# A change to a kernel

A Trainium2 kernel in Tile for eight cores. Each change is traced through the code before it is run; then its result is given, and at the end why.

## The inputs

From the reference program:

~~~python
D_MODEL = 1024
BATCH = 1
SEQ = 1024
DEPTH = 1
DEC_BATCH = 1
DEC_SEQ = 256
PAST_LEN = 128
N_META = 16
ATTN_WIDTH = 512
HYENA_WIDTH = D_MODEL - ATTN_WIDTH
N_HEADS = 4
QK_NOPE = 128
QK_ROPE = 64
V_HEAD = ATTN_WIDTH // N_HEADS
Q_LORA = 256
KV_LORA = 128
ROPE_BASE = 10000.0
Q_BLOCK = 128
HYENA_ORDER = 2
SHORT_CONV = 3
FILTER_EMB = 33
FILTER_BANDS = (FILTER_EMB - 1) // 2
FILTER_HIDDEN = 64
N_FILTERS = HYENA_ORDER * 2 * HYENA_WIDTH
DECAY_TARGET = 1e-2
FAST_DECAY_PCT = 0.3
SLOW_DECAY_PCT = 1.5
D_FF = 4 * D_MODEL
NORM_EPS = 1e-6
IN_COLS = Q_LORA + KV_LORA + QK_ROPE + (HYENA_ORDER + 1) * HYENA_WIDTH
kernel_name = "hymba_mla_hyena_encoder"
~~~

## The kernel

This version passes the check below. Parts that the changes do not touch are left out, as marked.

~~~python
import numpy as np
from concourse import mybir
import concourse.bass as bass
from concourse.replica_groups import get_cc_xor_peer_info
F32, BF, F16 = mybir.dt.float32, mybir.dt.bfloat16, mybir.dt.float16
ACT = mybir.ActivationFunctionType
OP = mybir.AluOpType
AX = mybir.AxisListType
GROUP = [list(range(8))]
EPS = 1e-6
LP, LS = 1040, 272
TP, NTP, TS, NTS = 106, 5, 72, 2
WP, WS = TP * NTP, TS * NTS
HC = WP // 2
CU = WP + 2 + WS + 2
# ... lines 16 to 161 stand in the diff
            if all(o + n <= o2 or o2 + m2 <= o or b < a2 or b2 < a for o2, m2, a2, b2 in placed):
# ... lines 163 to 168 stand in the diff
    return {"x_prompt": (None, every, None), "x_sample": (None, every, None), "hy_bias": (None, None, every)}
def _dft(L, T, nt, rows):
    W, H = T * nt, L // 2
    i = np.arange(W)[:, None].astype(np.float64)
    j = np.arange(W)[None, :].astype(np.float64)
    ce = np.cos(2 * np.pi * i * j / L)
    se = np.sin(2 * np.pi * i * j / L)
    co = np.cos(np.pi * (2 * j + 1) * i / L)
    so = np.sin(np.pi * (2 * j + 1) * i / L)
    ci = np.cos(np.pi * (2 * i + 1) * j / L)
# ... lines 179 to 194 left out
def _tables():
# ... lines 196 to 199 left out
    tv = np.zeros((128, 21), np.float32)
    for L, T, nt, o in ((LP, TP, NTP, 0), (LS, TS, NTS, 5)):
# ... lines 202 to 212 left out
    rope = np.zeros((8, 128, 176), np.float32)
# ... lines 214 to 217 left out
        rope[r] = np.concatenate([c, c, -s, s], 0)
    q = np.arange(128)
    pats = np.concatenate([(q[:, None] % m == q[None, :] % m) for m in (64, 32)], 1).astype(np.float32)
    return feats, tv, mats, rope, pats
def kernel(tc, ins, outs):
    nc = tc.nc
    feats_np, tv_np, mats_np, rope_np, pats_np = _tables()
    d_dp = nc.inline_tensor(_dft(LP, TP, NTP, 112), name="dft_p")
    d_ds = nc.inline_tensor(np.ascontiguousarray(_dft(LS, TS, NTS, 80).transpose(1, 0, 2, 3)), name="dft_s")
    d_feats = nc.inline_tensor(feats_np, name="feats_c")
    d_tv = nc.inline_tensor(tv_np, name="tv_c")
    d_mats = nc.inline_tensor(mats_np, name="mats_c")
    d_rope = nc.inline_tensor(rope_np, name="rope_c")
    d_pats = nc.inline_tensor(pats_np, name="pats_c")
    sync, act, dve, pool, pe = nc.sync, nc.scalar, nc.vector, nc.gpsimd, nc.tensor
    def mm(out, lhsT, rhs, start=True, stop=True, skip=False):
        return pe.matmul(out, lhsT, rhs, start=start, stop=stop, skip_group_check=skip)
    from contextlib import ExitStack
    es = ExitStack()
    with es:
        es.enter_context(nc.allow_non_contiguous_dma(reason="strips"))
        es.enter_context(nc.allow_low_precision(reason="16-bit operands"))
        es.enter_context(tc.manual_schedule(engines={mybir.EngineType.PE, mybir.EngineType.Activation, mybir.EngineType.DVE, mybir.EngineType.Pool, mybir.EngineType.SP}))
        cst = es.enter_context(tc.sbuf_pool(name="cst", bufs=1))
# ... lines 242 to 247 left out
        offs = _plan()
        made = {}
        def TL(shape, dt, name, first=True):
            if name in made:
                return made[name]
            n = (2 if dt != F32 else 4) * int(np.prod(shape[1:]))
            assert n <= SIZES[name][0], (name, n)
            made[name] = big.tile(shape, dt, name=name, tag=name, offset=offs[name])
            return made[name]
        def bank():
            return ps1.tile([128, 512], F32, name="bk", tag="bk")
# ... lines 259 to 262 left out
        def after(inst, other):
            tc.add_manual_dep(inst.ins, other.ins.name, SYNC_DEP, reason="load order")
        def bulk(out, in_, gate=None):
            i_ = sync.dma_start(out=out, in_=in_)
            if len(chain) >= 3:
                after(i_, chain[-3])
            if gate is not None:
                after(i_, gate)
            chain.append(i_)
            return i_
        mats = cst.tile([128, 512], F16, name="mats")
        I16, NI16, FM, DUP = (mats[:, 128 * i:128 * (i + 1)] for i in range(4))
# ... lines 275 to 278 left out
        xo1 = TL([128, 1024], BF, name="xo1")
        xo2 = TL([48, 1024], BF, name="xo2")
        vecF = TL([3, 128], BF, name="vecF")
        vecA = TL([8, 128], BF, name="vecA")
        vecK = TL([3, 128], BF, name="vecK")
        vecB = TL([11, 128], BF, name="vecB")
        vecC = TL([32, 128], BF, name="vecC")
        tv = TL([128, 21], F32, name="tv")
        ft = TL([33, 2, WP + WS], F16, name="ft")
        fw1 = TL([33, 64], BF, name="fw1")
        fw2 = TL([128, 128], BF, name="fw2")
        fw3 = TL([128, 4, 64], BF, name="fw3")
        dcr = TL([1, 4, 64], BF, name="dcr")
        wc = TL([128, 8, 512], BF, name="wc")
        rope = TL([128, 176], F32, name="rope")
        wu = TL([128, 8, 3, 64], BF, name="wu")
        vrow = {}
        def rows(q, tile_, base, lst):
            rowi = 0
            for nm, n in lst:
                q.dma_start(out=tile_[rowi:rowi + n, :], in_=ins[nm][0].rearrange("(k p) -> k p", p=128))
                vrow[nm] = base + rowi
                rowi += n
        sync.dma_start(out=xo1[:], in_=ins["x_prompt"][0, :, :])
        act.dma_start(out=mats[:], in_=d_mats[:, :])
        rows(act, vecA, 0, (("pre_mix_g", 8),))
# ... lines 305 to 328 stand in the diff
        cw = ins["conv_w"][0].rearrange("j (g c) -> j g c", g=3)
        vrow["conv"] = 11
        sync.dma_start(out=vecB[0:9, 0:64], in_=ins["conv_w"][0].rearrange("j (g c) -> (j g) c", g=3)[:, bass.ds(pid * 64, 64)])
        for j in range(3):
# ... lines 333 to 338 stand in the diff
            b_ = bank()
            mm(b_[:, 0:n], src[:, :], I16[0:n, 0:n])
            dve.tensor_copy(dst, b_[:, 0:n])
        def V(nm, i=0, n=1):
            return vt[:, vrow[nm] + i:vrow[nm] + i + n]
        def warm(n):
            b_ = bank()
            for _ in range(n):
                mm(b_[:, :], ones[:, 0:128], ones[:, :])
        def colnorm(dst, sq_parts, n, dim):
# ... lines 349 to 352 left out
            act.activation(ms[:, 0:n], b_[:, 0:n], ACT.Ln, scale=1.0 / dim, bias=epsT[:, 0:1])
            act.activation(dst, ms[:, 0:n], ACT.Exp, scale=-0.5)
        def rstd(dst, src, P, dim):
            ms = rot.tile([128, 1], F32, name="ms")
            act.activation(ms[0:P, :], src, ACT.Ln, scale=1.0 / dim, bias=epsT[0:P, 0:1])
            act.activation(dst, ms[0:P, :], ACT.Exp, scale=-0.5)
        def adv(gen, n=1):
            for _ in range(n):
                if next(gen, gen) is gen:
# ... lines 362 to 368 stand in the diff
        def run_streams():
            ready = {}
            need = {}
            while streams:
                best = None
                for g_ in streams:
                    nd = need.get(id(g_))
                    if nd is not None and nd not in flags:
                        continue
                    r = max(ready.get(id(g_), 0.0), flags.get(nd, 0.0) if nd is not None else 0.0)
# ... lines 379 to 383 left out
                r, g_ = best
                if r > clock["pe"]:
                    gap = r - clock["pe"]
                    if gap > 0.8:
                        warm(int((gap - 0.4) / 0.27))
                    clock["pe"] = r
                need.pop(id(g_), None)
                out = next(g_, None)
                if out is None:
                    streams.remove(g_)
                    continue
# ... lines 395 to 400 stand in the diff
                    clock[eng] = max(clock[eng], end) + d
                    end = clock[eng] + 0.1
                ready[id(g_)] = end + 0.1
                if len(out) > 2 and out[2]:
                    flags[out[2]] = end + 0.1
        TABLES = "natural_log_exp_and_others"
        act.preload_act_table_set(TABLES)
        scr = cst.tile([128, 8, 8], BF, name="scr")
# ... lines 409 to 430 stand in the diff
                b = bank()
                for k in range(4):
# ... lines 433 to 518 stand in the diff
        for k in range(0, 8, 2):
# ... lines 520 to 533 stand in the diff
        gmS, glS = TL([128, 256], BF, name="gmS"), TL([128, 256], BF, name="glS")
# ... lines 535 to 582 stand in the diff
            sd = TL([T, 2, 2, nt, 2, 64], F16, name="sd%d" % L)
            cb = TL([T, 4, nt, 2, 64], F16, name="cb%d" % L)
            for ab in range(2):
                f_, g_ = tq[:, ab, :, :, 0, :], tq[:, ab, :, :, 1, :]
                eng.tensor_tensor(sd[:, 0, ab], f_, g_, OP.add)
                eng.tensor_tensor(sd[:, 1, ab], f_, g_, OP.subtract)
            fl = lambda a: a.rearrange("p i o c -> p (i o c)")
            for ty in range(2):
# ... lines 591 to 597 stand in the diff
            yield "need", "cb%d" % L
            cb = cbs[L]
            nch = 2 if W > 512 else 1
            cw_ = W // nch
            for ri in range(2):
                t = get(nch)
                for c in range(nch):
                    for i in range(nt):
                        mm(t[0:64, c, 0:cw_], cb[:, 2 * ri, i, o_, :], D[0:T, ri, i, c * cw_:(c + 1) * cw_], start=i == 0, stop=i == nt - 1)
                        mm(t[64:128, c, 0:cw_], cb[:, 2 * ri + 1, i, o_, :], D[0:T, 2 + ri, i, c * cw_:(c + 1) * cw_], start=i == 0, stop=i == nt - 1)
                act.mul(K[:, o_, ri, :].rearrange("p (c w) -> p c w", c=nch), t[:, 0:nch, 0:cw_], 1.0 / L)
                pool.tensor_scalar(K[0:64, o_, ri, 0:1], K[0:64, o_, ri, 0:1], 0.5, None, OP.mult)
                busy("act", 0.65 if nch == 2 else 0.35)
                yield 0.27 * nt if nch == 2 else 0.15, (), ("K%s%d" % ("p" if nch == 2 else "s", o_) if ri else None)
        qa = TL([128, 4, 160], F16, name="qa")
        qr = TL([128, 4, 160], F16, name="qr")
        def queries():
            wqr = TL([128, 2, 4, 128], BF, name="wqr")
# ... lines 616 to 619 left out
            wukT = TL([128, 4, 128], F16, name="wukT")
# ... lines 621 to 624 left out
            qn = TL([128, 4, 160], F16, name="qn")
            qt = TL([128, 4, 160], F16, name="qt")
# ... lines 627 to 647 left out
            for c in range(2):
                b = bank()
                mm(b[:, 0:320], DUP, qt[:, 2 * c:2 * c + 2, :])
                act.copy(qr[:, 2 * c:2 * c + 2, :].rearrange("p h t -> p (h t)"), b[:, 0:320])
            yield 0.4, (("act", 1.0),), "q"
        U = TL([128, 3, CU], F16, name="U")
        Z = TL([128, 3, CU], F16, name="Z")
        pool.memset(Z[:, :, 0:1], 0.0)
        pool.memset(Z[:, :, CU - 1:CU], 0.0)
        def uproj(g):
            t = dbl()
            for c in range(2):
                w_ = 266
                for k in range(8):
                    a0 = c * w_
                    mm(t[0:64, c, 0:w_], wu[:, k, g, :], aT[:, k, a0:a0 + w_], start=k == 0, stop=k == 7)
                    b0 = 1042 - c * w_
                    mm(t[64:128, c, 0:w_], wu[:, k, g, :], aT[:, k, b0:b0 - w_:-1], start=k == 0, stop=k == 7)
            act.copy(U[:, g, 0:532].rearrange("p (c w) -> p c w", c=2), t[:, :, 0:266])
            yield 2.2, (("act", 0.7),)
            b = bank()
            for k in range(8):
                mm(b[0:64, 0:146], wu[:, k, g, :], aT[:, k, SB_:SB_ + 146], start=k == 0, stop=k == 7)
                b0 = SB_ + 274
                mm(b[64:128, 0:146], wu[:, k, g, :], aT[:, k, b0:b0 - 146:-1], start=k == 0, stop=k == 7)
            dve.tensor_copy(U[:, g, 532:678], b[:, 0:146])
            yield 0.6, (("dve", 0.3),)
            t = dbl()
            for c in range(2):
                for j in range(3):
                    mm(t[:, c, 0:265], dgc[:, 3 * j + g, :], U[:, g, 265 * c + j:265 * c + j + 265], start=j == 0, stop=j == 2)
            dve.tensor_copy(Z[:, g, 1:1 + WP].rearrange("p (c w) -> p c w", c=2), t[:, :, 0:265])
            pool.memset(Z[64:128, g, 1:2], 0.0)
            yield 0.85, (("dve", 0.7),), "zp%d" % g
            b = bank()
            for j in range(3):
                mm(b[:, 0:WS], dgc[:, 3 * j + g, :], U[:, g, SOFF + j:SOFF + j + WS], start=j == 0, stop=j == 2)
            dve.tensor_copy(Z[:, g, SOFF + 1:SOFF + 1 + WS], b[:, 0:WS])
            pool.memset(Z[64:128, g, SOFF + 1:SOFF + 2], 0.0)
            yield 0.25, (("dve", 0.3),), "zs%d" % g
        def hyena(T, nt, W, D, K, base, sfx):
# ... lines 689 to 693 left out
            for o_ in range(2):
                gate = Z[:, o_, base:base + W]
# ... lines 696 to 758 left out
            P, L = (128, LP) if nch == 2 else (32, LS)
            hsd = hsds[sfx]
            b = bank()
            for S in range(8):
                t0 = 16 + P * S
                c0 = t0 if S < 4 else W - 1 - L + t0
# ... lines 765 to 770 left out
        mx = TL([128, 8, 160], F16, name="mx")
        mixb = {}
        def attention():
# ... lines 774 to 846 left out
            qas = TL([128, 4, 32], F16, name="qas")
            qrs = TL([128, 4, 32], F16, name="qrs")
# ... lines 849 to 856 left out
            Ps = TL([128, 272], F16, name="Ps")
# ... lines 858 to 864 left out
            cx = TL([128, 4, 128], F16, name="cx")
# ... lines 866 to 874 left out
            PTs = TL([128, 3, 128], F16, name="PTs")
# ... lines 876 to 878 left out
            oS = TL([128, 4, 160], F32, name="oS")
# ... lines 880 to 887 left out
            cxs = TL([128, 128], F16, name="cxs")
# ... lines 889 to 894 left out
            sqo = TL([128, 4, 160], BF, name="sqo")
            act.activation(sqo[:], oS[:], ACT.Square)
            yield 0.15, (("dve", 0.3), ("act", 0.7))
            ro = TL([128, 160], F32, name="ro")
            colnorm(ro[:], [sqo[:, h, :] for h in range(4)], 160, 512)
            for h in range(4):
                dve.scalar_tensor_tensor(mx[:, h, :], oS[:, h, :], V("attn_out_g", h), ro[:], OP.mult, OP.mult)
            yield 0.4, (("act", 0.6), ("dve", 1.2)), "mx"
        def mixhalf():
            yield "need", "mx"
            for nm, P, c0, n in GR:
                mixb[nm] = bank()
                for k in range(4):
                    for j in range(128 // P):
                        mm(mixb[nm][P * j:P * (j + 1), 0:n], mx[:, k, c0:c0 + P], wo[:, k, j * n:(j + 1) * n], start=k == 0, stop=False)
                yield 1.0, ()
# ... lines 911 to 922 stand in the diff
            sends[sfx] = e2.remote_dma_broadcast_einops(hrcs[sfx][:], hsds[sfx][:], remote_sem=e2.sems[0 if sfx == "p" else 1],
                                                        rearrange="R p S c -> S p R c")
        def hyp():
            yield from hyena(TP, NTP, WP, dp, KP, 1, "p")
            send("p")
            yield 0.0, ()
        def hys():
            yield from hyena(TS, NTS, WS, dsm, KS, SOFF + 1, "s")
            yield "need", "hsdp"
            send("s")
            yield 0.0, ()
        def then(*gens):
            for g_ in gens:
                yield from g_
# ... lines 937 to 953 stand in the diff
        e2 = e2x.enter_context(cs)
        run_streams()
        e2.wait_inc(e2.sems[0], sends["p"], acquire=[hrcs["p"][:]])
        e2.wait_inc(e2.sems[1], sends["s"], acquire=[hrcs["s"][:]])
        e2x.close()
        hst = []
        for P, sfx in ((128, "p"), (32, "s")):
            junk = TL([128, 8, 64], BF, name="hj" + sfx)
# ... lines 962 to 968 stand in the diff
        for k in range(8):
            for hf in (0, 2):
                bulk(w2[k][:, hf:hf + 2, :], ins["w_ff2"][0, k * 512 + hf * 128:k * 512 + hf * 128 + 256, :].rearrange("(k p) c -> p k c", p=128))
        for (P, c0, hrc), st in zip(((128, 0, hrcs["p"]), (32, 128, hrcs["s"])), hst):
            rstd(st[0:P, 1:2], st[0:P, 0:1], P, 512)
            dg = rot.tile([128, 128], F16, name="hdg")
            dve.tensor_scalar(dg[0:P, 0:P], I16[0:P, 0:P], st[0:P, 1:2], None, OP.mult)
            t = dbl()
            for j in range(4):
                mm(t[:, 0, j * P:(j + 1) * P], hrc[:, 2 * j:2 * j + 2, :].rearrange("p r c -> p (r c)"), dg[0:P, 0:P])
            dve.tensor_tensor(mx[:, 4:8, c0:c0 + P], t[:, 0, 0:4 * P].rearrange("p (j t) -> p j t", j=4),
# ... lines 980 to 996 left out
        f_in = TL([128, 8, 160], BF, name="f_in")
        hres, yg, ssq, rs_, hbf = {}, {}, {}, {}, {}
        for nm, P, c0, n in GR:
            proj(lambda k: wo[:, k, :], mx, range(4, 8), P, c0, n, mixb[nm], 0, 7)
        for nm, P, c0, n in GR:
            ssq[nm] = square(mixb[nm][:, 0:n], n)
            yg[nm] = TL([128, n], F32, name="yg" + nm)
            dve.tensor_tensor(yg[nm][:], mixb[nm][:, 0:n], (gmS if nm == "S" else gmP)[:], OP.mult)
        for nm, P, c0, n in GR:
# ... lines 1006 to 1009 left out
        for nm, P, c0, n in GR:
            hbf[nm] = TL([128, n], BF, name="hb" + nm)
            dve.scalar_tensor_tensor(hbf[nm][:], yg[nm][:], rs_[nm][:, 0:1], xg[nm][:], OP.mult, OP.add)
        for nm, P, c0, n in GR:
            nt = n // 128
# ... lines 1015 to 1024 left out
        hid = TL([128, 32, 160], BF, name="hid")
        gat = {nm: TL([128, 8, n], BF, name="g" + nm) for nm, P, c0, n in GR}
        qv, aq = {}, {}
        def stats(nm, n):
# ... lines 1029 to 1035 left out
            dve.tensor_scalar(l_[:, 0:1], tt, 1.0 / 1024, EPS, OP.mult, OP.add)
            dve.reciprocal(l_[:, 1:2], l_[:, 0:1])
            dve.tensor_scalar(l_[:, 2:3], l_[:, 1:2], l_[:, 1:2], 1.0 / 1024, OP.mult, OP.mult)
            qv[nm], aq[nm] = l_[:, 1:2], l_[:, 2:3]
            pool.memset(gat[nm][:], 0.0)
            yield
        side = [stats(nm, n) for nm, P, c0, n in GR]
        for step, lo in enumerate(range(0, 32, 3)):
            n = min(3, 32 - lo)
# ... lines 1045 to 1051 stand in the diff
            if step == 1:
                for g_ in side:
                    adv(g_, 1)
            if step in (4, 6, 8):
                adv(side[(step - 4) // 2], 1)
        w2v = lambda k: w2[k // 4][:, k % 4, :]
        ys, zgs = {}, {}
        def ff2(nm, P, c0, n):
            ys[nm] = bank()
# ... lines 1061 to 1065 left out
            dve.scalar_tensor_tensor(zgs[nm][:], ys[nm][:, 0:n], qv[nm], (glS if nm == "S" else glP)[:], OP.mult, OP.mult)
            yield
        def emit(cc, gi, nm, P, c0, n):
# ... lines 1069 to 1071 left out
            rs = rl.tile([128, 1], F32, name="rs3")
            act.activation(rs[:], ms[:], ACT.Exp, scale=-0.5)
            o_ = TL([128, n], BF, name="oSm" if nm == "S" else "o" + nm)
            dve.scalar_tensor_tensor(o_[:], zgs[nm][:], rs[:, 0:1], hres[nm][:], OP.mult, OP.add)
            for arm in tc.SwitchCoreId([mybir.EngineType.Pool], n=128):
                r = arm.logical % 8
                to = get_cc_xor_peer_info(arm.logical, r, node_id_4=arm.node_id_4)
                cc.remote_dma(gat[nm][:, r, :], o_[:], remote_sem=cc.sems[gi], pid=to.peer_pid,
                              routing_id=to.peer_routing_id, dma_engine_mask=to.peer_dma_mask)
                if r == 0:
                    tot = sum(bin(get_cc_xor_peer_info(arm.logical ^ q, q, node_id_4=arm.node_id_4).peer_dma_mask).count("1") for q in range(8))
                    cc.wait_inc(cc.sems[gi], tot, acquire=[gat[nm][:]])
# ... lines 1084 to 1090 left out
        with tc.collective(replica_groups=GROUP, shared_outs=[gat[nm][:] for nm in ("A", "B", "S")], sems=3) as cc:
# ... lines 1092 to 1100 left out
        for g_ in GR:
            store(*g_)
~~~

## The check

Each version is built for the chip and then run in the instruction-level simulator with its race detector on. The run must end, and the outputs must be finite and agree with the reference within bounds. A version can fail by a data race, a semaphore race, a deadlock, NaN or inf, wrong values, a read of memory that it has not written, or a refusal by the build. The simulator fills memory that was never written with NaN and refuses most reads of bytes that still belong to an earlier tile. Tile gives a tile its slot at its first write; tiles of one tag take their slots in the order in which the code first writes them, while other ready work may be reordered; a deadlock over slots is found when the kernel is built. The race detector takes semaphore waits and drains, with what follows from them, as order. Queue order serves between TensorE's matmuls and transposes, except in the row-tile case below; on another engine it does not order a compute instruction's write after an earlier compute instruction's read, whatever the distance. It also counts as data races, when nothing orders them, two engines on one PSUM bank and 32-partition quadrant, reads included; two matmuls from different row tiles of one tiling mode into one bank and quadrant; and two Pool instructions in which different Q7 cores both read or both write the same 16 partitions, the cores being counted from each operand's start partition. A wait on an engine's compute instruction covers its earlier compute instructions. Most reads of SBUF or PSUM bytes last written under another tensor's name are refused, padding included.

## Change 1, to the kernel above

~~~diff
--- before.py
+++ after.py
@@ -14,148 +14,151 @@
 HC = WP // 2
 CU = WP + 2 + WS + 2
 SOFF = WP + 2
-PB, SB_ = 0, 1044
+SB_ = 1045
 SIZES = {
-    'wu': (3072, 0, 3),
-    'hjs': (1024, 6, 6),
-    'hjp': (1024, 6, 6),
+    'wu': (3072, 0, 6),
+    'hjs': (1024, 8, 8),
+    'hjp': (1024, 8, 8),
     'xo1': (2048, 0, 0),
     'xo2': (2048, 0, 0),
     'vecF': (256, 0, 0),
     'vecA': (256, 0, 1),
-    'vecB': (256, 0, 2),
-    'vecC': (256, 0, 5),
-    'tv': (84, 0, 3),
+    'vecB': (256, 0, 1),
+    'vecC': (256, 0, 7),
+    'tv': (84, 0, 4),
     'ft': (2696, 0, 1),
     'fw1': (128, 0, 1),
     'fw2': (256, 0, 2),
     'vecK': (256, 0, 1),
-    'dcP': (5120, 1, 3),
-    'dcS': (2048, 1, 3),
-    'fw3': (512, 0, 3),
+    'dcP': (5120, 1, 2),
+    'dcS': (2048, 1, 4),
+    'fw3': (512, 0, 4),
     'dcr': (512, 0, 2),
     'wc': (8192, 0, 1),
-    'rope': (704, 0, 4),
-    'dp': (31800, 0, 5),
-    'dsm': (3456, 0, 5),
-    'wq': (3072, 0, 4),
-    'wkv': (2048, 0, 5),
-    'wo': (16384, 0, 7),
-    'w1_0': (8192, 0, 8),
-    'w1_1': (8192, 0, 8),
-    'w1_2': (8192, 5, 8),
-    'w1_3': (8192, 5, 8),
-    'w1_4': (8192, 5, 8),
-    'w1_5': (8192, 6, 8),
-    'w1_6': (8192, 6, 8),
-    'w1_7': (8192, 6, 8),
+    'rope': (704, 0, 7),
+    'dp': (31800, 0, 7),
+    'dsm': (3456, 0, 7),
+    'wq': (3072, 0, 7),
+    'wkv': (2048, 0, 7),
+    'wo': (16384, 1, 9),
+    'w1_0': (8192, 7, 10),
+    'w1_1': (8192, 7, 10),
+    'w1_2': (8192, 7, 10),
+    'w1_3': (8192, 7, 10),
+    'w1_4': (8192, 7, 10),
+    'w1_5': (8192, 8, 10),
+    'w1_6': (8192, 8, 10),
+    'w1_7': (8192, 8, 10),
     'aown': (2816, 0, 1),
-    'aT': (21120, 0, 3),
+    'aT': (21120, 0, 6),
     'fy': (2696, 1, 2),
     'fr': (2696, 1, 2),
     'hid1': (1348, 1, 2),
-    'hid2': (1348, 2, 3),
-    'adc': (1024, 1, 3),
+    'hid2': (1348, 1, 4),
+    'adc': (1024, 1, 4),
     'tapP': (5120, 2, 3),
-    'tapS': (2048, 2, 3),
-    'KP': (8480, 2, 5),
-    'KS': (2304, 2, 5),
-    'sd1040': (5120, 2, 3),
-    'sd272': (2048, 2, 3),
-    'cb1040': (5120, 2, 3),
-    'cb272': (2048, 2, 5),
+    'tapS': (2048, 4, 5),
+    'KP': (8480, 2, 7),
+    'KS': (2304, 2, 7),
+    'sd1040': (5120, 3, 3),
+    'sd272': (2048, 5, 5),
+    'cb1040': (5120, 3, 7),
+    'cb272': (2048, 5, 7),
     'sq1': (640, 1, 1),
     'sq2': (352, 1, 1),
     'rq': (640, 1, 1),
     'rk': (704, 1, 1),
-    'kvo': (704, 1, 5),
-    'kva': (5120, 1, 5),
-    'cqn': (640, 1, 4),
-    'wqr': (2048, 4, 4),
-    'wukT': (1024, 4, 4),
-    'qn': (1280, 4, 4),
-    'qa': (1280, 4, 5),
-    'qt': (1280, 4, 4),
-    'qr': (1280, 4, 5),
-    'U': (4068, 2, 3),
-    'Z': (4068, 1, 5),
-    'dgb': (512, 2, 5),
-    'zfp': (1280, 2, 5),
-    'zfs': (512, 2, 5),
-    'prp': (4240, 2, 5),
-    'prs': (1152, 2, 5),
-    'YTp': (2560, 2, 5),
-    'YTs': (1024, 2, 5),
-    'PQp': (1060, 2, 5),
-    'PQs': (288, 2, 5),
-    'zo0p': (1060, 2, 5),
-    'zo0s': (288, 2, 5),
-    'zo1p': (1060, 2, 5),
-    'zo1s': (288, 2, 5),
-    'hsd128': (1024, 2, 5),
-    'hsd32': (1024, 2, 5),
-    'hrc128': (1024, 2, 6),
-    'hrc32': (1024, 2, 6),
-    'kvK': (2560, 5, 5),
-    'kvM': (256, 5, 5),
-    'kss': (512, 5, 5),
-    'PT': (8192, 5, 5),
-    'PTm': (1024, 5, 5),
-    'sm': (160, 5, 5),
-    'mxm': (16, 5, 5),
-    'smeta': (256, 5, 5),
-    'Pt0': (2080, 5, 5),
-    'Pt1': (2080, 5, 5),
-    'cx': (1024, 5, 5),
-    'oS': (2560, 5, 5),
-    'qas': (256, 5, 5),
-    'qrs': (256, 5, 5),
-    'Ps': (544, 5, 5),
-    'PTs': (768, 5, 5),
-    'cxs': (256, 5, 5),
-    'sqo': (1280, 5, 5),
-    'ro': (640, 5, 5),
-    'mx': (2560, 5, 7),
-    'w2_0': (8192, 6, 9),
-    'w2_1': (8192, 6, 9),
-    'w2_2': (8192, 6, 9),
-    'w2_3': (8192, 6, 9),
-    'w2_4': (8192, 6, 9),
-    'w2_5': (8192, 6, 9),
-    'w2_6': (8192, 6, 9),
-    'w2_7': (8192, 6, 9),
-    'f_in': (2560, 7, 8),
-    'xA': (1024, 0, 8),
-    'xB': (1024, 0, 8),
-    'xS': (512, 0, 8),
-    'gmP': (1024, 0, 7),
-    'gmS': (512, 0, 7),
-    'glP': (1024, 0, 10),
-    'glS': (512, 0, 10),
-    'ygA': (2048, 7, 8),
-    'ygB': (2048, 7, 8),
-    'ygS': (1024, 7, 8),
-    'hA': (2048, 7, 10),
-    'hB': (2048, 7, 10),
-    'hS': (1024, 7, 10),
-    'hbA': (1024, 7, 7),
-    'hbB': (1024, 7, 7),
-    'hbS': (512, 7, 7),
-    'zgA': (2048, 9, 10),
-    'zgB': (2048, 9, 10),
-    'zgS': (1024, 9, 10),
-    'oA': (1024, 9, 10),
-    'oB': (1024, 9, 10),
-    'oSm': (512, 9, 10),
-    'gA': (8192, 8, 10),
-    'gB': (8192, 8, 10),
-    'gS': (4096, 8, 10),
-    'dgc': (2304, 2, 3),
-    'hid': (10240, 8, 9),
+    'kvo': (704, 1, 7),
+    'kva': (5120, 1, 7),
+    'cqn': (640, 1, 7),
+    'wqr': (2048, 0, -1),
+    'wukT': (1024, 0, -1),
+    'qn': (1280, 0, -1),
+    'qa': (1280, 2, 7),
+    'qt': (1280, 0, -1),
+    'qr': (1280, 2, 7),
+    'U': (4068, 1, 6),
+    'Z': (4068, 1, 7),
+    'dgb': (512, 1, 7),
+    'zfp': (1280, 2, 7),
+    'zfs': (512, 2, 7),
+    'prp': (4240, 2, 7),
+    'prs': (1152, 2, 7),
+    'YTp': (2560, 2, 7),
+    'YTs': (1024, 2, 7),
+    'PQp': (1060, 2, 7),
+    'PQs': (288, 2, 7),
+    'zo0p': (1060, 2, 7),
+    'zo0s': (288, 2, 7),
+    'zo1p': (1060, 2, 7),
+    'zo1s': (288, 2, 7),
+    'hsd128': (1024, 2, 7),
+    'hsd32': (1024, 2, 7),
+    'hrc128': (1024, 2, 8),
+    'hrc32': (1024, 2, 8),
+    'kvK': (2560, 2, 7),
+    'kvM': (256, 2, 7),
+    'kss': (512, 2, 7),
+    'PT': (8192, 2, 7),
+    'PTm': (1024, 2, 7),
+    'sm': (160, 2, 7),
+    'mxm': (16, 2, 7),
+    'smeta': (256, 2, 7),
+    'Pt0': (4160, 2, 7),
+    'Pt1': (2080, 0, -1),
+    'cx': (1024, 2, 7),
+    'oS': (2560, 0, -1),
+    'qas': (256, 2, 7),
+    'qrs': (256, 2, 7),
+    'Ps': (544, 2, 7),
+    'PTs': (768, 2, 7),
+    'cxs': (256, 2, 7),
+    'sqo': (1280, 0, -1),
+    'ro': (640, 2, 7),
+    'mx': (2560, 2, 9),
+    'w2_0': (8192, 8, 11),
+    'w2_1': (8192, 8, 11),
+    'w2_2': (8192, 8, 11),
+    'w2_3': (8192, 8, 11),
+    'w2_4': (8192, 8, 11),
+    'w2_5': (8192, 8, 11),
+    'w2_6': (8192, 8, 11),
+    'w2_7': (8192, 8, 11),
+    'f_in': (2560, 9, 10),
+    'xA': (1024, 0, 10),
+    'xB': (1024, 0, 10),
+    'xS': (512, 0, 10),
+    'gmP': (1024, 0, 9),
+    'gmS': (512, 0, 9),
+    'glP': (1024, 0, 12),
+    'glS': (512, 0, 12),
+    'ygA': (2048, 9, 10),
+    'ygB': (2048, 9, 10),
+    'ygS': (1024, 9, 10),
+    'hA': (2048, 9, 12),
+    'hB': (2048, 9, 12),
+    'hS': (1024, 9, 12),
+    'hbA': (1024, 9, 9),
+    'hbB': (1024, 9, 9),
+    'hbS': (512, 9, 9),
+    'zgA': (2048, 11, 12),
+    'zgB': (2048, 11, 12),
+    'zgS': (1024, 11, 12),
+    'oA': (1024, 11, 12),
+    'oB': (1024, 11, 12),
+    'oSm': (512, 11, 12),
+    'gA': (8192, 10, 12),
+    'gB': (8192, 10, 12),
+    'gS': (4096, 10, 12),
+    'dgc': (2304, 1, 6),
+    'hid': (10240, 10, 11),
 }
+INSIDE = {'wqr': ('PT', 0), 'wukT': ('PT', 2048), 'qn': ('PT', 3072), 'qt': ('PT', 4352), 'Pt1': ('Pt0', 2080), 'oS': ('Pt0', 0), 'sqo': ('Pt0', 2560)}
 def _plan():
     placed, offs = [], {}
-    for nm, (n, a, b) in sorted(SIZES.items(), key=lambda kv: (-(kv[1][2] - kv[1][1] >= 5), -kv[1][0])):
+    for nm, (n, a, b) in sorted(SIZES.items(), key=lambda kv: (-(kv[1][2] - kv[1][1] >= 6), -kv[1][0])):
+        if nm in INSIDE:
+            continue
         n = (n + 31) // 32 * 32
         cands = sorted([0] + [o + m for o, m, _, _ in placed])
         for o in cands:
@@ -163,6 +166,8 @@
                 break
         placed.append((o, n, a, b))
         offs[nm] = o
+    for nm, (host, o) in INSIDE.items():
+        offs[nm] = offs[host] + o
     return offs
 def input_shard_spec():
     every = ("core_a", "core_b", "hbm")
@@ -305,24 +310,14 @@
         sync.dma_start(out=xo2[0:32, :], in_=ins["x_sample"][0, :, :])
         sync.dma_start(out=xo2[32:48, :], in_=ins["meta_tokens"][:, :])
         dve.memset(fw2[:], 0.0)
-        sync.dma_start(out=fw1[:], in_=ins["f_w1"][0])
-        for i, nm in enumerate(("f_b1", "f_freq", "f_b2")):
-            sync.dma_start(out=vecF[i:i + 1, :].rearrange("p (r c) -> p r c", r=2), in_=ins[nm][:, :].unsqueeze(1).to_broadcast([1, 2, 64]))
-        sync.dma_start(out=ft[:], in_=d_feats[:, :, :])
+        for hf in (0, 4):
+            sync.dma_start(out=wc[:, hf:hf + 4, 0:448], in_=ins["w_in"][0, hf * 128:(hf + 4) * 128, 0:448].rearrange("(k p) c -> p k c", p=128))
         pid = sync.partition_id()
         sync.dma_start(out=dcr[:], in_=ins["f_decay"][:, :].rearrange("k (q c) -> k q c", q=4)[:, :, bass.ds(pid * 64, 64)])
-        for hf in (0, 4):
-            bulk(wc[:, hf:hf + 4, 0:448], ins["w_in"][0, hf * 128:(hf + 4) * 128, 0:448].rearrange("(k p) c -> p k c", p=128))
-        sync.dma_start(out=tv[:], in_=d_tv[:, :])
-        sync.dma_start(out=vecK[0:2, :], in_=ins["q_norm_g"][0].rearrange("(k p) -> k p", p=128))
-        sync.dma_start(out=vecK[2:3, :], in_=ins["kv_norm_g"][0].rearrange("(k p) -> k p", p=128))
-        vrow["q_norm_g"], vrow["kv_norm_g"] = 8, 10
-        sync.dma_start(out=rope[:], in_=d_rope[bass.ds(pid, 1), :, :].rearrange("a p c -> (a p) c"))
-        for g in (2, 0, 1):
+        def load_wu(g):
             sync.dma_start(out=wu[:, :, g, :],
                            in_=ins["w_in"][0, :, 448 + 512 * g:448 + 512 * (g + 1)].rearrange("(k p) c -> p k c", p=128)[:, :, bass.ds(pid * 64, 64)])
-        sync.dma_start(out=fw2[0:64, 0:64], in_=ins["f_w2"][0])
-        sync.dma_start(out=fw2[64:128, 64:128], in_=ins["f_w2"][0])
+        load_wu(2)
         for hf in (0, 64):
             sync.dma_start(out=fw3[hf:hf + 64, :, :],
                            in_=ins["f_w3"][0].rearrange("k (q c) -> k q c", q=4)[:, :, bass.ds(pid * 64, 64)])
@@ -333,6 +328,20 @@
             sync.dma_start(out=vecB[3 * j:3 * j + 3, 64:128], in_=cw[2 - j, :, bass.ds(pid * 64, 64)])
         sync.dma_start(out=vecB[9:11, :].rearrange("o (r c) -> o r c", r=2), in_=ins["hy_bias"][0].unsqueeze(1).to_broadcast([2, 2, 64]))
         vrow["hyb"] = 20
+        sync.dma_start(out=rope[:], in_=d_rope[bass.ds(pid, 1), :, :].rearrange("a p c -> (a p) c"))
+        for g in (0, 1):
+            load_wu(g)
+        def pool_loads():
+            pool.dma_start(out=fw1[:], in_=ins["f_w1"][0])
+            pool.dma_start(out=ft[:], in_=d_feats[:, :, :])
+            for i, nm in enumerate(("f_b1", "f_freq", "f_b2")):
+                pool.dma_start(out=vecF[i:i + 1, :].rearrange("p (r c) -> p r c", r=2), in_=ins[nm][:, :].unsqueeze(1).to_broadcast([1, 2, 64]))
+            for hf in (0, 64):
+                pool.dma_start(out=fw2[hf:hf + 64, hf:hf + 64], in_=ins["f_w2"][0])
+            pool.dma_start(out=tv[:], in_=d_tv[:, :])
+            pool.dma_start(out=vecK[0:2, :], in_=ins["q_norm_g"][0].rearrange("(k p) -> k p", p=128))
+            pool.dma_start(out=vecK[2:3, :], in_=ins["kv_norm_g"][0].rearrange("(k p) -> k p", p=128))
+            vrow["q_norm_g"], vrow["kv_norm_g"] = 8, 10
         vt = cst.tile([128, 64], F32, name="vt")
         vtF = cst.tile([128, 4], F32, name="vtF")
         def flip(dst, src, n):
@@ -362,7 +371,7 @@
                     return False
             return True
         streams = []
-        clock = {"pe": 0.0, "act": 0.0, "dve": 0.0}
+        clock = {"pe": 13.2, "act": 13.5, "dve": 13.5, "pool": 14.0}
         flags = {}
         def busy(eng, d):
             clock[eng] = max(clock[eng], clock["pe"]) + d
@@ -395,6 +404,9 @@
                 if out[0] == "need":
                     need[id(g_)] = out[1]
                     continue
+                if out[0] == "at":
+                    ready[id(g_)] = out[1]
+                    continue
                 clock["pe"] += out[0]
                 end = clock["pe"]
                 for eng, d in out[1]:
@@ -409,22 +421,29 @@
         with tc.collective(replica_groups=GROUP, shared_outs=[scr[:]], sems=1) as cc:
             n0 = cc.remote_dma_broadcast_einops(scr[:], ones[:, 0:8], remote_sem=cc.sems[0], repeat="R p c -> S p R c")
             cc.wait_inc(cc.sems[0], n0, acquire=[scr[:]])
+        pool_loads()
         warm(8)
         aown = TL([128, 8, 176], F16, name="aown")
         aT = TL([128, 8, 1320], F16, name="aT")
-        for lo, hi in ((0, 1), (1041, 1045), (1317, 1320)):
+        kva = TL([128, 8, 2, 160], F16, name="kva")
+        for lo, hi in ((0, 2), (1042, 1046), (1318, 1320)):
             dve.memset(aT[:, :, lo:hi], 0.0)
-        TOK = ((xo1, 128, 0), (xo2, 48, 128))
-        rss = []
-        for xt, P, c0 in TOK:
+        CF = WP + WS
+        MAGIC = 12582912.0
+        fpar = cst.tile([128, 3], F32, name="fpar")
+        fy = TL([128, CF], F32, name="fy")
+        fr = TL([128, CF], F32, name="fr")
+        ec = es.enter_context(ExitStack())
+        aTp, aTs = aT[:, :, 18:1042], aT[:, :, SB_ + 17:SB_ + 273]
+        cc = ec.enter_context(tc.collective(replica_groups=GROUP, shared_outs=[aTp, aTs, kva[:]], sems=2))
+        def xnorm(xt, P):
             junk = rot.tile([128, 1024], BF, name="junk")
             ss = rot.tile([128, 1], F32, name="ss")
             act.activation(junk[0:P, :], xt[0:P, :], ACT.Square, accum_out=ss[0:P, :])
             rs = rot.tile([128, 1], F32, name="rs")
             rstd(rs[0:P, :], ss[0:P, :], P, 1024)
-            rss.append(rs)
-        flip(vt[:, 0:8], vecA, 8)
-        for (xt, P, c0), rs in zip(TOK, rss):
+            return rs
+        def xscale(xt, P, c0, rs):
             dg = rot.tile([128, 128], F16, name="dg")
             dve.tensor_scalar(dg[0:P, 0:P], I16[0:P, 0:P], rs[0:P, :], None, OP.mult)
             for kk in range(2):
@@ -433,86 +452,102 @@
                     mm(b[:, k * P:(k + 1) * P], xt[0:P, (kk * 4 + k) * 128:(kk * 4 + k + 1) * 128], dg[0:P, 0:P])
                 dve.tensor_tensor(aown[:, kk * 4:kk * 4 + 4, c0:c0 + P], b[:, 0:4 * P].rearrange("p (k t) -> p k t", k=4),
                                   V("pre_mix_g", kk * 4, 4).unsqueeze(2).to_broadcast([128, 4, P]), OP.mult)
-        dve.tensor_copy(aT[:, :, 1:17], aown[:, :, 160:176])
-        dve.tensor_copy(aT[:, :, SB_ + 1:SB_ + 17], aown[:, :, 160:176])
-        kva = TL([128, 8, 2, 160], F16, name="kva")
-        ec = es.enter_context(ExitStack())
-        cc = ec.enter_context(tc.collective(replica_groups=GROUP, shared_outs=[aT[:], kva[:]], sems=2))
-        n1 = cc.remote_dma_broadcast_einops(aT[:, :, 17:1041], aown[:, :, 0:128], remote_sem=cc.sems[0], repeat="R p k t -> S p k (R t)")
-        n2 = cc.remote_dma_broadcast_einops(aT[:, :, SB_ + 17:SB_ + 273], aown[:, :, 128:160], remote_sem=cc.sems[0], repeat="R p k t -> S p k (R t)")
-        cc.wait_inc(cc.sems[0], n1 + n2, acquire=[aT[:]])
-        CF = WP + WS
-        MAGIC = 12582912.0
-        fpar = cst.tile([128, 3], F32, name="fpar")
-        fy = TL([128, CF], F32, name="fy")
-        fr = TL([128, CF], F32, name="fr")
-        def wrap(pieces, bias):
-            for pt, lo, n in pieces:
-                act.activation(fy[:, lo:lo + n], pt, ACT.Identity, scale=fpar[:, 0:1], bias=bias)
-            dve.tensor_scalar(fr[:], fy[:], MAGIC, MAGIC, OP.add, OP.subtract)
-            dve.tensor_tensor(fy[:], fy[:], fr[:], OP.subtract)
+        rsP = xnorm(xo1, 128)
+        flip(vt[:, 0:8], vecA, 8)
+        xscale(xo1, 128, 0, rsP)
+        n1 = cc.remote_dma_broadcast_einops(aTp, aown[:, :, 0:128], remote_sem=cc.sems[0], repeat="R p k t -> S p k (R t)")
+        rsS = xnorm(xo2, 48)
         flip(vtF[:, 0:3], vecF, 3)
-        dve.tensor_scalar(fpar[:, 0:1], vtF[:, 1:2], 1.0 / (2 * np.pi), None, OP.mult)
-        dve.tensor_scalar(fpar[:, 1:3], vtF[:, 0:3:2], fpar[:, 0:1], None, OP.mult)
         pieces = []
         for lo in (0, 337):
             b = bank()
             mm(b[0:64, 0:337], fw1[:, :], ft[:, 0, lo:lo + 337])
             mm(b[64:128, 0:337], fw1[:, :], ft[:, 1, lo:lo + 337])
             pieces.append((b[:, 0:337], lo, 337))
-        wrap(pieces, fpar[:, 1:2])
+        xscale(xo2, 48, 128, rsS)
+        n2 = cc.remote_dma_broadcast_einops(aTs, aown[:, :, 128:160], remote_sem=cc.sems[0], repeat="R p k t -> S p k (R t)")
+        pool.tensor_copy(wc[:, :, 448:480], wc[:, :, 416:448])
+        pool.tensor_copy(wc[:, :, 480:512], wc[:, :, 384:416])
+        def wrap_in(pieces, bias):
+            for pt, lo, n in pieces:
+                act.activation(fy[:, lo:lo + n], pt, ACT.Identity, scale=fpar[:, 0:1], bias=bias)
+        def wrap():
+            dve.tensor_scalar(fr[:], fy[:], MAGIC, MAGIC, OP.add, OP.subtract)
+            dve.tensor_tensor(fy[:], fy[:], fr[:], OP.subtract)
+        dve.tensor_scalar(fpar[:, 0:1], vtF[:, 1:2], 1.0 / (2 * np.pi), None, OP.mult)
+        dve.tensor_scalar(fpar[:, 1:3], vtF[:, 0:3:2], fpar[:, 0:1], None, OP.mult)
+        wrap_in(pieces, fpar[:, 1:2])
+        wrap()
+        dve.tensor_copy(aT[:, :, 2:18], aown[:, :, 160:176])
+        dve.tensor_copy(aT[:, :, SB_ + 1:SB_ + 17], aown[:, :, 160:176])
         b = bank()
         mm(b[:, 0:256], ones[0:1, 0:128], dcr[:].rearrange("a q c -> a (q c)"))
         adc = TL([128, 256], F32, name="adc")
         act.activation(adc[:], b[:, 0:256], ACT.Abs)
+        hid1 = TL([128, CF], F16, name="hid1")
+        act.activation(hid1[:], fy[:], ACT.Sin, scale=6.283184)
         dcP = TL([TP, NTP, 2, 256], F16, name="dcP")
         dcS = TL([TS, NTS, 2, 256], F16, name="dcS")
         def decay(dst, T, o, i):
             for ab in range(2):
                 bias = tv[0:T, 14 + o + i:15 + o + i] if ab else 0.0
                 act.activation(dst[:, i, ab, :], adc[0:T, :], ACT.Exp, scale=tv[0:T, 7 * ab + o + i:7 * ab + o + i + 1], bias=bias)
-        for i in range(3):
-            decay(dcP, TP, 0, i)
-        dve.tensor_copy(wc[:, :, 448:480], wc[:, :, 416:448])
-        dve.tensor_copy(wc[:, :, 480:512], wc[:, :, 384:416])
         ck = bank()
         for m in range(2):
             for k in range(8):
                 mm(ck[:, m * 176:(m + 1) * 176], wc[:, k, 256 + m * 128:384 + m * 128], aown[:, k, :], start=k == 0, stop=k == 7)
-        sq2 = TL([128, 176], BF, name="sq2")
-        act.activation(sq2[:], ck[:, 0:176], ACT.Square)
+        pieces = []
+        for lo in (0, 337):
+            b = bank()
+            mm(b[:, 0:337], fw2[:, :], hid1[:, lo:lo + 337])
+            pieces.append((b[:, 0:337], lo, 337))
+        wrap_in(pieces, fpar[:, 2:3])
+        wrap()
+        hid2 = TL([128, CF], F16, name="hid2")
+        act.activation(hid2[:], fy[:], ACT.Sin, scale=6.283184)
+        act.preload_act_table_set(TABLES)
         cq = bank()
         for m in range(2):
             for k in range(8):
                 mm(cq[:, m * 160:(m + 1) * 160], wc[:, k, m * 128:(m + 1) * 128], aown[:, k, 0:160], start=k == 0, stop=k == 7)
-        sq1 = TL([128, 2, 160], BF, name="sq1")
-        act.activation(sq1[:].rearrange("p m t -> p (m t)"), cq[:, 0:320], ACT.Square)
+        sq2 = TL([128, 176], BF, name="sq2")
+        act.activation(sq2[:], ck[:, 0:176], ACT.Square)
         flip(vt[:, 8:11], vecK, 3)
+        flip(vt[:, 11:22], vecB, 11)
+        dgc = TL([128, 9, 128], F16, name="dgc")
+        dgb = TL([128, 2, 128], F16, name="dgb")
         rq = TL([128, 160], F32, name="rq")
         rk = TL([128, 176], F32, name="rk")
         kvo = TL([128, 2, 176], F16, name="kvo")
         colnorm(rk[:], [sq2[:]], 176, 128)
         dve.tensor_tensor(kvo[:, 1, :], ck[:, 176:352], rope[:], OP.mult)
+        k_done = dve.scalar_tensor_tensor(kvo[:, 0, :], ck[:, 0:176], V("kv_norm_g"), rk[:], OP.mult, OP.mult)
+        n3 = cc.remote_dma_broadcast_einops(kva[:], kvo[:, :, 0:160], remote_sem=cc.sems[1], repeat="R p a t -> S p R a t")
+        sq1 = TL([128, 2, 160], BF, name="sq1")
+        act.activation(sq1[:].rearrange("p m t -> p (m t)"), cq[:, 0:320], ACT.Square)
         colnorm(rq[:], [sq1[:, 0, :], sq1[:, 1, :]], 160, 256)
-        hid1 = TL([128, CF], F16, name="hid1")
-        act.activation(hid1[:], fy[:], ACT.Sin, scale=6.283184)
-        dve.scalar_tensor_tensor(kvo[:, 0, :], ck[:, 0:176], V("kv_norm_g"), rk[:], OP.mult, OP.mult)
-        n1 = cc.remote_dma_broadcast_einops(kva[:], kvo[:, :, 0:160], remote_sem=cc.sems[1], repeat="R p a t -> S p R a t")
-        cc.wait_inc(cc.sems[1], n1, acquire=[kva[:]])
-        ec.close()
+        for q in (2, 5, 8, 0, 3, 6, 1, 4, 7):
+            dve.tensor_scalar(dgc[:, q, :], I16, V("conv", q), None, OP.mult)
         cqn = TL([128, 2, 160], F16, name="cqn")
         for m in range(2):
-            q_done = dve.scalar_tensor_tensor(cqn[:, m, :], cq[:, m * 160:(m + 1) * 160], V("q_norm_g", m), rq[:], OP.mult, OP.mult)
+            dve.scalar_tensor_tensor(cqn[:, m, :], cq[:, m * 160:(m + 1) * 160], V("q_norm_g", m), rq[:], OP.mult, OP.mult)
+        for o_ in range(2):
+            dve.tensor_scalar(dgb[:, o_, :], I16, V("hyb", o_), None, OP.mult)
+        rows(pool, vecC, 22, (("attn_out_g", 4), ("hy_out_g", 4), ("post_mix_g", 8), ("pre_mlp_g", 8), ("post_mlp_g", 8)))
+        pats = cst.tile([128, 256], F32, name="pats")
+        pool.dma_start(out=pats[:], in_=d_pats[:, :])
+        cc.wait_inc(cc.sems[0], n1 + n2, acquire=[aTp, aTs])
+        cc.wait_inc(cc.sems[1], n3, acquire=[kva[:]])
+        ec.close()
         dp = TL([112, 6, NTP, WP], F16, name="dp")
         dsm = TL([80, 6, NTS, WS], F16, name="dsm")
-        bulk(dp[:, 0], d_dp[0], gate=q_done)
-        for q in (2, 1, 3):
+        wq = TL([128, 2, 768], BF, name="wq")
+        wkv = TL([128, 1024], BF, name="wkv")
+        bulk(wq[:], ins["w_uq"][0].rearrange("(k p) c -> p k c", p=128), gate=k_done)
+        bulk(wkv[:], ins["w_ukv"][0])
+        for q in (0, 2, 1, 3):
             bulk(dp[:, q], d_dp[q])
         bulk(dsm[:], d_ds[:, :, :, :])
-        wq = TL([128, 2, 768], BF, name="wq")
-        bulk(wq[:], ins["w_uq"][0].rearrange("(k p) c -> p k c", p=128))
-        wkv = TL([128, 1024], BF, name="wkv")
-        bulk(wkv[:], ins["w_ukv"][0])
         for q in (4, 5):
             bulk(dp[:, q], d_dp[q])
         wo = TL([128, 8, 1024], BF, name="wo")
@@ -520,14 +555,9 @@
             bulk(wo[:, k:k + 2, :], ins["w_o"][0, k * 128:(k + 2) * 128, :].rearrange("(k p) c -> p k c", p=128))
         w1 = [None] * 8
         def load_w1(k, gate=None):
-            w1[k] = TL([128, 4096], BF, name="w1_%d" % k)
-            for hf in range(2):
-                bulk(w1[k][:, hf * 2048:(hf + 1) * 2048], ins["w_ff1"][0, k * 128:(k + 1) * 128, hf * 2048:(hf + 1) * 2048], gate=gate)
-        for k in range(2):
-            load_w1(k)
-        rows(pool, vecC, 22, (("attn_out_g", 4), ("hy_out_g", 4), ("post_mix_g", 8), ("pre_mlp_g", 8), ("post_mlp_g", 8)))
-        pats = cst.tile([128, 256], F32, name="pats")
-        pool.dma_start(out=pats[:], in_=d_pats[:, :])
+            w1[k] = TL([128, 8, 512], BF, name="w1_%d" % k)
+            for hf in (0, 4):
+                bulk(w1[k][:, hf:hf + 4, :], ins["w_ff1"][0, hf * 128:(hf + 4) * 128, 512 * k:512 * (k + 1)].rearrange("(k p) c -> p k c", p=128), gate=gate)
         xA, xB = TL([128, 512], BF, name="xA"), TL([128, 512], BF, name="xB")
         xS = TL([128, 256], BF, name="xS")
         gmP, glP = TL([128, 512], BF, name="gmP"), TL([128, 512], BF, name="glP")
@@ -535,48 +565,27 @@
         def late_rows():
             for j in range(2):
                 for tl, nm in ((gmP, "post_mix_g"), (glP, "post_mlp_g")):
-                    pool.dma_start(out=tl[64 * j:64 * (j + 1), :], in_=ins[nm][:, 512 * j:512 * (j + 1)].to_broadcast([64, 512]))
+                    sync.dma_start(out=tl[64 * j:64 * (j + 1), :], in_=ins[nm][:, 512 * j:512 * (j + 1)].to_broadcast([64, 512]))
                 for tl, r0 in ((xA, 0), (xB, 64)):
-                    pool.dma_start(out=tl[64 * j:64 * (j + 1), :], in_=ins["x_prompt"][0, r0:r0 + 64, 512 * j:512 * (j + 1)])
+                    sync.dma_start(out=tl[64 * j:64 * (j + 1), :], in_=ins["x_prompt"][0, r0:r0 + 64, 512 * j:512 * (j + 1)])
             for j in range(4):
                 for tl, nm in ((gmS, "post_mix_g"), (glS, "post_mlp_g")):
-                    pool.dma_start(out=tl[32 * j:32 * (j + 1), :], in_=ins[nm][:, 256 * j:256 * (j + 1)].to_broadcast([32, 256]))
-                pool.dma_start(out=xS[32 * j:32 * (j + 1), :], in_=ins["x_sample"][0, :, 256 * j:256 * (j + 1)])
-        pieces = []
-        for lo in (0, 337):
-            b = bank()
-            mm(b[:, 0:337], fw2[:, :], hid1[:, lo:lo + 337])
-            pieces.append((b[:, 0:337], lo, 337))
-        wrap(pieces, fpar[:, 2:3])
-        hid2 = TL([128, CF], F16, name="hid2")
-        act.activation(hid2[:], fy[:], ACT.Sin, scale=6.283184)
-        act.preload_act_table_set(TABLES)
-        for i in range(3, 5):
-            decay(dcP, TP, 0, i)
-        for i in range(2):
-            decay(dcS, TS, 5, i)
-        flip(vt[:, 11:22], vecB, 11)
-        dgc = TL([128, 9, 128], F16, name="dgc")
-        for q in (2, 5, 8, 0, 3, 6, 1, 4, 7):
-            dve.tensor_scalar(dgc[:, q, :], I16, V("conv", q), None, OP.mult)
-        dgb = TL([128, 2, 128], F16, name="dgb")
-        for o_ in range(2):
-            dve.tensor_scalar(dgb[:, o_, :], I16, V("hyb", o_), None, OP.mult)
-        tapP = TL([TP, 2, NTP, 256], F16, name="tapP")
-        tapS = TL([TS, 2, NTS, 256], F16, name="tapS")
+                    sync.dma_start(out=tl[32 * j:32 * (j + 1), :], in_=ins[nm][:, 256 * j:256 * (j + 1)].to_broadcast([32, 256]))
+                sync.dma_start(out=xS[32 * j:32 * (j + 1), :], in_=ins["x_sample"][0, :, 256 * j:256 * (j + 1)])
         KP = TL([128, 2, 2, WP], F32, name="KP")
         KS = TL([128, 2, 2, WS], F32, name="KS")
         cbs = {}
-        def taps(tap, dcs, T, nt, off, L, key):
+        def taps(nm, dcs, T, nt, off, do, L, key):
+            tap = TL([T, 2, nt, 256], F16, name=nm)
             for i in range(nt):
+                decay(dcs, T, do, i)
                 t = dbl()
                 for ab in range(2):
                     mm(t[0:T, ab, 0:256], hid2[64 * ab:64 * ab + 64, off + T * i:off + T * (i + 1)],
                        fw3[64 * ab:64 * ab + 64, :, :].rearrange("k q c -> k (q c)"))
                 dve.tensor_tensor(tap[:, :, i, :], t[0:T, :, 0:256], dcs[:, i], OP.mult)
-                yield 0.2, ()
-                busy("dve", 0.65)
-            eng = dve
+                yield 0.2, (("act", 0.9), ("dve", 0.65))
+            eng = dve if nt > 2 else pool
             tq = tap[:].rearrange("p ab i (o d c) -> p ab i o d c", o=2, d=2)
             for o_ in range(2):
                 eng.memset(tq[0:1, 0, 0, o_, 1, :], 0.0)
@@ -591,7 +600,7 @@
                 eng.tensor_tensor(fl(cb[:, 2 * ty]), fl(sd[:, ty, 0]), fl(sd[:, ty, 1]), OP.add if ty == 0 else OP.subtract)
                 eng.tensor_tensor(fl(cb[:, 2 * ty + 1]), fl(sd[:, ty, 0]), fl(sd[:, ty, 1]), OP.subtract if ty == 0 else OP.add)
             cbs[L] = cb
-            yield 0.0, (("dve", 3.0 if nt > 2 else 1.5),), key
+            yield 0.0, (("dve", 3.0),) if nt > 2 else (("pool", 4.0),), key
         def get(nch):
             return dbl()[:] if nch == 2 else bank()[:].unsqueeze(1)
         def spectra(o_, T, nt, W, D, K, L):
@@ -659,9 +668,9 @@
             for c in range(2):
                 w_ = 266
                 for k in range(8):
-                    a0 = c * w_
+                    a0 = 1 + c * w_
                     mm(t[0:64, c, 0:w_], wu[:, k, g, :], aT[:, k, a0:a0 + w_], start=k == 0, stop=k == 7)
-                    b0 = 1042 - c * w_
+                    b0 = 1043 - c * w_
                     mm(t[64:128, c, 0:w_], wu[:, k, g, :], aT[:, k, b0:b0 - w_:-1], start=k == 0, stop=k == 7)
             act.copy(U[:, g, 0:532].rearrange("p (c w) -> p c w", c=2), t[:, :, 0:266])
             yield 2.2, (("act", 0.7),)
@@ -911,12 +920,20 @@
         GR = (("A", 64, 0, 512), ("B", 64, 64, 512), ("S", 32, 128, 256))
         args_p = (TP, NTP, WP, dp, KP, LP)
         args_s = (TS, NTS, WS, dsm, KS, LS)
+        def att_all():
+            yield "at", 18.5
+            flip(vt[:, 22:54], vecC, 32)
+            yield from queries()
+            yield from attention()
         def weights():
-            flip(vt[:, 22:54], vecC, 32)
+            for key in ("zs0", "zs1", "zs2", "cb%d" % LS):
+                yield "need", key
+            load_w1(0)
+            load_w1(1)
             late_rows()
             for k in (2, 3, 4):
                 load_w1(k)
-            yield from attention()
+            yield 0.0, ()
         cs = tc.collective(replica_groups=GROUP, shared_outs=[hrcs["p"][:], hrcs["s"][:]], sems=2)
         sends = {}
         def send(sfx):
@@ -937,17 +954,20 @@
         def guarded(key, gen):
             yield "need", key
             yield from gen
+        def at(t, gen):
+            yield "at", t
+            yield from gen
         streams.extend([
-            then(uproj(2)),
+            weights(),
+            uproj(2),
+            then(taps("tapP", dcP, TP, NTP, 0, 0, LP, "cb%d" % LP), taps("tapS", dcS, TS, NTS, WP, 5, LS, "cb%d" % LS)),
+            at(24.5, spectra(0, *args_p)),
             hyp(),
-            taps(tapP, dcP, TP, NTP, 0, LP, "cb%d" % LP),
-            spectra(0, *args_p),
             uproj(0),
-            taps(tapS, dcS, TS, NTS, WP, LS, "cb%d" % LS),
             then(spectra(1, *args_p), uproj(1)),
             hys(),
-            then(spectra(0, *args_s), spectra(1, *args_s)),
-            guarded("zs1", guarded("cb%d" % LS, then(queries(), weights()))),
+            at(26.5, then(spectra(0, *args_s), spectra(1, *args_s))),
+            att_all(),
             mixhalf(),
         ])
         e2x = es.enter_context(ExitStack())
@@ -962,9 +982,8 @@
             st = rot.tile([128, 2], F32, name="hst")
             hq = act.activation(junk[0:P], hrcs[sfx][:], ACT.Square, accum_out=st[0:P, 0:1])
             hst.append(st)
-        load_w1(5, gate=hq)
-        load_w1(6)
-        load_w1(7)
+        for k in (5, 6, 7):
+            load_w1(k)
         w2 = [TL([128, 4, 1024], BF, name="w2_%d" % k) for k in range(8)]
         for k in range(8):
             for hf in (0, 2):
@@ -1045,7 +1064,7 @@
             b = bank()
             for f in range(lo, lo + n):
                 for k in range(8):
-                    mm(b[:, (f - lo) * 160:(f - lo + 1) * 160], w1[k][:, f * 128:(f + 1) * 128], f_in[:, k, :], start=k == 0, stop=k == 7)
+                    mm(b[:, (f - lo) * 160:(f - lo + 1) * 160], w1[f // 4][:, k, (f % 4) * 128:(f % 4 + 1) * 128], f_in[:, k, :], start=k == 0, stop=k == 7)
             r_ = rl.tile([128, 480], BF, name="r_")
             act.activation(r_[:, 0:n * 160], b[:, 0:n * 160], ACT.Relu)
             dve.tensor_tensor(hid[:, lo:lo + n, :].rearrange("p f t -> p (f t)"), r_[:, 0:n * 160], r_[:, 0:n * 160], OP.mult)
~~~

### Trace

1. Hunks in order.
   - `SB_` goes 1044 to 1045. `SIZES` gets new phases. `INSIDE` places `wqr`, `wukT`, `qn`, `qt` in `PT`, and `Pt1`, `oS`, `sqo` in `Pt0`.
   - Loads are reordered; filter loads go to the Pool queue (`pool_loads`).
   - `clock` starts near 13 with a `pool` entry; streams may yield `"at"`.
   - The front is reordered: `kva` is made earlier, `shared_outs=[aTp, aTs, kva[:]]`, aT columns move by one, both waits go to the end, and the `wc` copies move to Pool.
   - `w1` is split by output columns.
   - `taps` makes its own tile and calls `decay`; the small filter runs on Pool.
   - `uproj` indices shift, stream order and guards change, and the matmul in the feed-forward reads `w1[f // 4]`.

2. aT columns. Zeros are written at 0..1, 1042..1045 and 1318..1319. Meta goes to 2..17 and 1046..1061, prompt to 18..1041, sample to SB_+17 = 1062 up to 1317. All 1320 columns have exactly one writer.
   `a0 = 1 + c * w_` reads 1..266, then 267..532. `b0 = 1043 - c * w_` reads 1043 down to 778, then 777 down to 512. The sample reads 1045..1190, and 1319 down to 1174. Every index is the old one plus one, as the data are. The printed lines no longer use `PB`.

3. Could a peer's write meet a local write in aT? The local copies of meta go to 2..17 and 1046..1061, while `aTp` and `aTs` start at 18 and 1062. The byte ranges are disjoint. The readers follow `cc.wait_inc(cc.sems[0], n1 + n2, acquire=[aTp, aTs])`. `sems[0]` counts both sends and is waited on once for the sum, and `sems[1]` has only `n3`, so no wait can be met by a foreign increment.

4. Does `kva` (phase 1..7), shared from the opening of the collective, lie on `xo2` (phase 0), which is read after that? The plan places tiles whose last phase is six or more past their first before the others: dp at 0..31808, aT to 52928, wo (16384) to 69312, kva to 74432. `xo1` then takes the first offset free in phase 0. dp and aT block it; wo, phase 1..9, does not. So `xo1` is at 52928, `xo2` at 54976 and `vecF` at 57024, all inside wo. wo is loaded after `ec.close()`, after all reads of these tiles. Entering the collective does not wait for `xo2`.

5. Other phases. `dcP` (1,2) is last read in the loop of the large taps; `sd1040` (3,3) follows it. `tapS` (4,5) starts after the large taps end, since `then` runs them in sequence. `dcS`, `hid2`, `adc`, `tv` and `fw3` end at 4, and `sd272` (5,5) follows the loop that reads them. `w1_0` to `w1_4` start at 7; `weights` first needs `zs0`, `zs1`, `zs2` and `cb272`, by which point every printed use of aT, wu, U, dgc and the small taps is issued. `w1_5` and up, and w2, come after `run_streams()`. No tile is claimed while an older occupant still has a later printed use.

6. `INSIDE` sums: wqr 0..2048, wukT to 3072, qn to 4352, qt to 5632, within PT's 8192. `att_all` runs `queries` fully, then `attention`, and `qa` and `qr` are separate. In Pt0, Pt1 is 2080..4160, oS 0..2560, sqo 2560..3840. `oS` is created after `cx` and `PTs`. The uses of Pt0 and Pt1 stand in left-out lines, before those allocations as far as the printed order shows. oS and sqo do not overlap. Each is written under its own name before it is read.

7. Space during the large taps, roughly: dp, aT, wo, wq, wkv, dsm and wu are about 81 KB; spectra, hyena and attention tiles bring it near 165 KB; taps, sums and decay to about 181 KB. The Trainium skill's SBUF page gives about 208 KiB usable. The pool's size is left out, so the total is not decided to the byte.

8. Front values. `wc` columns 448..511 are written by `pool.tensor_copy` from 416..447 and 384..415, both loaded by the two sync DMAs, before the ck matmul reads 384..511. GpSimd works on SBUF here. `vrow["q_norm_g"]` is set by `pool_loads()` before `V` needs it. fw2's memset on DVE precedes its two DMAs in code, an overlap that Tile orders. `hid1` is taken from fy before the second `wrap_in` rewrites fy. The last Sin is followed by `act.preload_act_table_set(TABLES)`, and the Exp in `decay` comes later.

9. Banks: ck and cq are both held through the flips and `colnorm`, with one further bank at a time; the two pieces are released by `wrap_in` before cq is taken. That is three or four at once. The first pieces are held across `xscale`, also three at once. Slots come from a free pool, so ck need not be freed in rotation.

10. Streams. `"at"` sets `ready` and continues. `weights` needs keys that `uproj` and `taps` yield; `uproj(1)` depends only on `spectra(1)`, which depends on `cb1040`. There is no cycle. `mixhalf` still holds three banks, now perhaps beside more hyena steps, because attention starts at 18.5. The size of ps1 is left out, so this remains a small risk of deadlock.

11. Pool in the small taps. Both operands and outputs start at partition 0, T = 72, all SBUF. The write to partitions 64..71 is by core 4. A later `pool.memset(Z[64:128, g, ...])` counts its cores from 64, so core 0 writes there. Could the two be unordered? Their bytes differ. The kernel above already has this pair in `pool.memset(Z[:, :, 0:1], 0.0)` before the same memset; whether a wait separates them is not printed. The new pair may differ in its neighbours, so a data race stays possible but not shown.

12. w1: `w1[k]` holds rows as 8 blocks and columns 512k..512k+511. For f = 0 the read is w1[0], columns 0..127; f = 17 reads w1[4], columns 128..255; f = 31 reads w1[7], columns 384..511. The matrix product is unchanged, and each tile has 8·512·2 = 8192 bytes.

13. Weighing. No certain fault was found. The riskiest new access is the remote write into aT beside local writes, closed by the disjoint ranges and the acquire of `aTp` and `aTs`. What remains possible is the Pool core pair first, then bank pressure. The forecast is that the version passes.

Verdict before the run: it passes the check (chance of passing: 66 in 100).

### Result

The version passed the check.

## Why change 1 passed

A near version failed with a data race:

~~~text
concourse.bass_interp.WorkerRaceCondition: Worker process crashed during simulation: 1 (exit code 1), 2 (exit code 1), 3 (exit code 1), 4 (exit code 1), 5 (exit code 1), 6 (exit code 1), 7 (exit code 1), 8 (exit code 1)
Worker 1 raised bass_rust.RaceCondition: Multi-core race on aT_189: prior op issued by core 0, current op issued by core 0 (detected on core 0)
WRITE(aT_189) without proper synchronization with prior op WRITE(aT_189) that updates collective_1_88 to 2, but this WRITE only waited on collective_1_88 >= 0.
The two writes touch different bytes of one aligned 4-byte SBUF block, which the hardware read-modify-writes as a unit.
[cut]
~~~

From that version to this one (the hunks that bear on the fault; 3 others are left out):

~~~diff
--- before.py
+++ after.py
@@ -15,5 +15,5 @@
 CU = WP + 2 + WS + 2
 SOFF = WP + 2
-PB, SB_ = 0, 1044
+SB_ = 1045
 SIZES = {
     'wu': (3072, 0, 6),
@@ -427,5 +427,5 @@
         aT = TL([128, 8, 1320], F16, name="aT")
         kva = TL([128, 8, 2, 160], F16, name="kva")
-        for lo, hi in ((0, 1), (1041, 1045), (1317, 1320)):
+        for lo, hi in ((0, 2), (1042, 1046), (1318, 1320)):
             dve.memset(aT[:, :, lo:hi], 0.0)
         CF = WP + WS
@@ -435,5 +435,5 @@
         fr = TL([128, CF], F32, name="fr")
         ec = es.enter_context(ExitStack())
-        aTp, aTs = aT[:, :, 17:1041], aT[:, :, SB_ + 17:SB_ + 273]
+        aTp, aTs = aT[:, :, 18:1042], aT[:, :, SB_ + 17:SB_ + 273]
         cc = ec.enter_context(tc.collective(replica_groups=GROUP, shared_outs=[aTp, aTs, kva[:]], sems=2))
         def xnorm(xt, P):
@@ -479,5 +479,5 @@
         wrap_in(pieces, fpar[:, 1:2])
         wrap()
-        dve.tensor_copy(aT[:, :, 1:17], aown[:, :, 160:176])
+        dve.tensor_copy(aT[:, :, 2:18], aown[:, :, 160:176])
         dve.tensor_copy(aT[:, :, SB_ + 1:SB_ + 17], aown[:, :, 160:176])
         b = bank()
@@ -669,7 +669,7 @@
                 w_ = 266
                 for k in range(8):
-                    a0 = c * w_
+                    a0 = 1 + c * w_
                     mm(t[0:64, c, 0:w_], wu[:, k, g, :], aT[:, k, a0:a0 + w_], start=k == 0, stop=k == 7)
-                    b0 = 1042 - c * w_
+                    b0 = 1043 - c * w_
                     mm(t[64:128, c, 0:w_], wu[:, k, g, :], aT[:, k, b0:b0 - w_:-1], start=k == 0, stop=k == 7)
             act.copy(U[:, g, 0:532].rearrange("p (c w) -> p c w", c=2), t[:, :, 0:266])
~~~

The easiest place to break was aT, where `dve.tensor_copy(aT[:, :, 2:18], aown[:, :, 160:176])` and its sample twin now come after both broadcasts are issued. They wait for no arrival.

The near version's ranges were already disjoint. Its prompt range `aT[:, :, 17:1041]` began at byte 34 (F16), next to the local copy's last column, 16, at bytes 32..33. Both lie in block 32..35. The sample start, 1061 (byte 2122), shared block 2120..2123 with column 1060.

The message states the deciding rule: the two writes "touch different bytes of one aligned 4-byte SBUF block", which is read-modify-written as a unit. The prior write raises `collective_1_88` to 2, which fits one sender's push, likely the prompt one. The current write, likely the meta copy, only waited on `collective_1_88 >= 0`, so for no arrival. The message does not name the pair.

Now `aTp` is 18..1041 (bytes 36 to 2084) and `aTs` is 1062..1317 (bytes 2124 to 2636). All four limits, and the 2640-byte row step, are multiples of 4. The memset bounds moved to suit, and `uproj` reads one column further on.

The kernel before the change had odd starts too, but its copies stood before the collective opened, with whole `aT[:]` in `shared_outs`.

On a chip. No chip run of this version is shown, and a pass in the simulator leaves that open.

The trace in hindsight. Step 3 reached the right place and verdict but on a reason that does not decide. "The byte ranges are disjoint" is true, yet equally true of the near version, which raced. What decides is that the boundaries fall on 4-byte blocks, which neither step 3 nor step 13 examined. Step 2's columns recount correctly and supply the starts 18 and 1062.

Step 13 is false in one point: the disjoint ranges and the acquire do not close the risk. `cc.wait_inc` does not hold accesses that come before it, and the meta copies come before it and write outside `aTp` and `aTs`.

Step 6 rested on left-out uses of `Pt0` and `Pt1`, step 7 on an unprinted pool size, step 9 on how slots are freed, and step 10 on the size of ps1. The pass settles the space, bank-deadlock and Pool-core doubts of steps 7, 10 and 11 for this build and simulator. Differing bytes alone would not have closed step 11.

To carry over. When local writes are moved after a remote push into the same 2-byte tile, check that each boundary between the two ranges falls on a 4-byte address, since disjoint columns are not enough.
